# A change to a kernel

A Trainium2 kernel in raw Bass. Each change is traced through the code before it is run; then its result is given, and at the end why.

## The inputs

From the reference program:

~~~python
D_MODEL = 1024
BATCH = 1
SEQ = 512
DEPTH = 1
CHUNK = 64
SSD_HEADS = 16
SSD_HEAD_DIM = 64
SSD_INNER = SSD_HEADS * SSD_HEAD_DIM
SSD_GROUPS = 2
SSD_STATE = 128
SSD_CONV = 4
SSD_SCAN_CHUNK = CHUNK
CONV_DIM = SSD_INNER + 2 * SSD_GROUPS * SSD_STATE
SB_HEADS = 16
SB_HEAD_DIM = 64
SB_INNER = SB_HEADS * SB_HEAD_DIM
SB_BLOCK = 128
N_BRANCH = 2
IN_SIZES = (SSD_INNER, CONV_DIM, SSD_HEADS, SB_INNER, SB_INNER, SB_INNER, SB_INNER, N_BRANCH * D_MODEL)
IN_COLS = sum(IN_SIZES)
EPS = 1e-6
NSA_HEADS = 8
NSA_KV_GROUPS = 2
NSA_HEAD_DIM = 64
CMP_LEN = 32
CMP_STRIDE = 16
CMP_HIDDEN = 128
SLC_LEN = 64
N_SELECT = 16
WINDOW = 512
Q_BLOCK = 128
FORCE_SCORE = 1e4
HGRN_HEADS = 4
HGRN_KEY_DIM = 128
HGRN_VAL_DIM = 128
HGRN_CHUNK = 64
D_FF = -(-8 * D_MODEL // (3 * 256)) * 256
RMS_EPS = 1e-6
NSA_WIDTH = NSA_HEADS * NSA_HEAD_DIM
NSA_KV_WIDTH = NSA_KV_GROUPS * NSA_HEAD_DIM
HGRN_KEY_WIDTH = HGRN_HEADS * HGRN_KEY_DIM
HGRN_VAL_WIDTH = HGRN_HEADS * HGRN_VAL_DIM
def setup_inputs(seed=0):
    out = dict(first_inputs(seed))
    for name, value in second_inputs(seed + 1).items():
        if name != "x":
            out[name + "_2"] = value
    return out
def setup_inputs(seed=0):
    import zlib
    import numpy as np
    out = dict(_drawn_inputs(seed))
    spreads = {}
    factors = {'b_gate': 8.0,
     'd_skip': 2.67,
     'norm_mix_2': 6.008,
     'q_norm_2': 8.0,
     'k_norm_2': 8.0,
     'cmp_pos_k_2': 3.506,
     'hgrn_lb_logits_2': 3.363,
     'hgrn_o_norm_2': 8.0,
     'norm_ffn_2': 16.727,
     'cmp_pos_v_2': 6.54}
    for name, (base, spread) in spreads.items():
        noise = np.random.default_rng([zlib.crc32(name.encode()), seed]).standard_normal(out[name].shape)
        drawn = base * np.exp(spread * noise) if base else spread * noise
        out[name] = jnp.asarray(drawn.astype(out[name].dtype))
    for name, factor in factors.items():
        out[name] = (out[name] * factor).astype(out[name].dtype)
    return out
~~~

## The kernel

This version passes the check below. Parts that the changes do not touch are left out, as marked.

~~~python
from contextlib import ExitStack
import numpy as np
import concourse.bass as bass
from concourse import mybir
ALU = mybir.AluOpType
ACT = mybir.ActivationFunctionType
AX = mybir.AxisListType
F32 = mybir.dt.float32
F32R = mybir.dt.float32r
BF16 = mybir.dt.bfloat16
U8 = mybir.dt.uint8
P = 128
T = 512
D = 1024
NT = T // P
# ... lines 16 to 18 left out
HD = 64
# ... lines 20 to 24 left out
SH = 16
# ... lines 26 to 43 left out
def weave(*streams, weights=None):
    ends = [np.arange(1, len(s) + 1) for s in streams]
    if weights:
        ends[0] = np.cumsum(weights)
    keyed = [((ends[n][i] - 0.5) / ends[n][-1], n, i, x) for n, s in enumerate(streams) for i, x in enumerate(s)]
    return [x for *_, x in sorted(keyed, key=lambda k: k[:3])]
def plan():
    blocks, tiles, steps = [], [], []
    def tile(kind, i):
        tiles.append((kind, i))
        return len(tiles) - 1
# ... lines 55 to 61 left out
    def token(w, col, kind, half, src, k0=0, kn=NK):
# ... lines 63 to 89 left out
    for row in normed(["x"], gap=1):
        steps += row[::-1] if row[-1][0] != "turn" else row
    steps.append(("small", "dt", tile("dt_t", 0)))
    for j in range(XC // 2):
        block_ = feature("w_in", [(XBC0 + 256 * j, 256)], [("xbc", 2 * j), ("xbc", 2 * j + 1)], "AA")
        if j == 1:
            block_ = weave(block_, [("dt", i) for i in range(3)])
        steps += block_
        if j == 0:
            steps.append(("smallturn", "dt", tile("dt", 0)))
        if j == 2:
            steps.append(("ssd_decay",))
        if j >= 1:
            steps.extend([("xturn", 2 * j - 2), ("xturn", 2 * j - 1)])
    kq = []
    for name, c0 in (("k", K0), ("q", Q0)):
        for j in range(4):
            kq += feature("w_in", [(c0 + 256 * j, 256)], [(name, 2 * j), (name, 2 * j + 1)], "AA")
    steps += weave([("ssd", c, part) for c in range(NT) for part in range(5)], kq)
    for half in range(2):
# ... lines 110 to 116 stand in the diff
    steps += weave([("sb", u) for u in range(SH * NT)], gs)
    steps += [("sb", SH * NT + i) for i in range(SB_LAG + 1)]
    for j in range(4):
        steps += feature("w_in", [(ZS0 + 256 * j, 256)], [("z_sb", 2 * j), ("z_sb", 2 * j + 1)], "AA")
    for c in range(NK):
        steps += feature("gate_sb", [(G0 + D + P * c, P), (P * c, P)], [("gate2", c), ("y_sb", c)], "AB")
    for c in range(NK):
        steps.append(("merge", c))
# ... lines 125 to 127 left out
    steps += out1[:-8] + last_block(out1[-8:], rows_[:7])
    steps += kv[:2] + [("positions",)] + rows_[7] + kv[2:4] + rows_[8] + kv[4:5] + rows_[9] + kv[5:6] + rows_[10] + kv[6:]
    steps += feature("w_in_2", [(KC0, 256)], [("kcv", 0), ("kcv", 1)], "AA")
    steps.append(("pos",))
    qn = token("w_in_2", 0, "qn", 0, "A")
    steps += qn[:8] + last_block(qn[8:], normed(["qk"], ()))
    steps.append(("small", "gates", tile("gates_t", 0)))
    head = lambda h: feature("w_in_2", [(HQ0 + P * h, P), (HF0 + P * h, P)], [("hq", h), ("hf", h)], "AA")
    steps += weave([("compress", i) for i in range(4)] + [("qkturn", i, tile("turn_qk", i)) for i in range(6)], head(0))
    steps.append(("smallturn", "gates", tile("gates", 0)))
    steps += weave([("cmp", qt, i) for qt in range(NT) for i in range(3)], token("w_in_2", HI0, "hi", 0, "A"))
# ... lines 139 to 152 left out
        for half in range(2):
# ... lines 154 to 204 left out
    bank, before = {}, {}
# ... lines 206 to 211 left out
        before[g] = last.get(bank[g])
# ... lines 213 to 250 left out
def plan_splits():
# ... lines 252 to 257 left out
    for s in STEPS:
# ... lines 259 to 266 left out
        if s[0] == "gemm":
            b = BLOCKS[s[1]]
            for j, k in sliced(b, s[2]):
                ts = [j] if b["form"] == "token" else range(NT)
                need[s[1], j, k] = max(last[b["srcs"][j], t, b["kb"] + k] for t in ts)
# ... lines 272 to 278 left out
class Columns:
    def __init__(self, spans):
        self.spans, self.width = {}, 0
        for name, n in spans:
            self.spans[name] = slice(self.width, self.width + n)
            self.width += n
    def at(self, name):
        return self.spans[name]
# ... lines 287 to 297 stand in the diff
LAST_DOWN = len(TILES) - 8
MERGE_AFTER = max(n for n, b in enumerate(BLOCKS) if b["w"] == "gate_sb")
TURNS = [s for s in SPLITS if s[0] in ("turn", "nsa")]
def block_of(kind):
# ... lines 302 to 305 left out
T_READY = [sum(s[0] == "tile" for s in PRODUCTS[:p + 1]) for p in range(len(PRODUCTS))]
def emit(nc, dram, spill, out):
    ctx = ExitStack()
    with ctx:
        def sb(name, shape, dt=F32):
            return ctx.enter_context(nc.sbuf_tensor(name, shape, dt))
        def sem(name):
            return ctx.enter_context(nc.semaphore(name))
        wraw = [sb(f"wraw{i}", [P, PIECE]) for i in range(2)]
        whi = [sb(f"whi{i}", [P, BLK], F32R) for i in range(2)]
        wlo = [sb(f"wlo{i}", [P, BLK], F32R) for i in range(2)]
        swraw = sb("swraw", [P, NK * 24])
        sw2 = sb("sw2", [P, NK * 48], F32R)
        halves_of_small = lambda cols: sw2[:, 0:2 * NK * cols].rearrange("p (a b c) -> p a b c", b=2, c=cols)
        small_by_chunk = lambda cols: swraw[:, 0:NK * cols].rearrange("p (a c) -> p a c", c=cols)
        a_hi, a_lo = sb("a_hi", [P, NK, T], F32R), sb("a_lo", [P, NK, T], F32R)
        b_hi, b_lo = sb("b_hi", [P, NK, T], F32R), sb("b_lo", [P, NK, T], F32R)
        ACTS = {"A": (a_hi, a_lo), "B": (b_hi, b_lo)}
        cst = sb("cst", [P, CST.width])
# ... lines 325 to 338 stand in the diff
            if len(shape) == 3:
                v = v.rearrange("p (a b c) -> p a b c", b=shape[1], c=shape[2])
            return v
        used = [0]
# ... lines 343 to 347 left out
        ident = cst[:, CST.at("ident")]
# ... lines 349 to 354 left out
        identb = cstb[:, CSTB.at("ident")]
        strict = cstb[:, CSTB.at("strict")]
        after = cstb[:, CSTB.at("after")]
        def V(name, i=0, n=1):
            a = VEC.at(name).start
            return vec[:, a + i:a + i + n]
# ... lines 361 to 366 left out
        xdd = mem(56, [D])
        sc = mem(60, [2, P])
        ee = mem(61, [2, 4, P])
# ... lines 370 to 375 stand in the diff
        craw = mem(0, [2, T])
        cacc = mem(48, [2, T])
        csig = mem(52, [2, T])
# ... lines 379 to 396 left out
        qt_ = mem(8, [NT, 512])
        kcf = mem(48, [2, T])
        kc2 = mem(24, [2, 2, T])
# ... lines 400 to 405 stand in the diff
        cpT = mem(10, [NT, 2, P])
        vcd = mem(14, [2, 4, HD])
        hid = mem(52, [2, 2, 32])
# ... lines 409 to 413 left out
        np_ = [mem(kb, [2, T]) for kb in (24, 28, 60)]
# ... lines 415 to 418 left out
        hset = [[mem(kb, [T]) for kb in kbs] for kbs in ((72, 74, 76, 78), (4, 6, 8, 78))]
        hqk = [[mem(kb, [T]) for kb in kbs] for kbs in ((80, 86), (84, 82))]
# ... lines 421 to 447 left out
        s_w = [sem(f"s_w{i}") for i in range(2)]
        s_sw = sem("s_small_weights")
        s_cst, s_ident = sem("s_constants"), sem("s_identity")
        s_tri, s_hg = sem("s_decays_spread"), sem("s_hgrn_gated")
        s_x = [sem(f"s_x{t}") for t in range(NT)]
        s_row = {name: sem("s_row_" + name) for name in ROWS}
        s_yz, s_spill, s_back = sem("s_gated"), sem("s_residual_stored"), sem("s_residual_back")
        s_kc2, s_pos, s_posr = sem("s_kc_spread"), sem("s_positions_hidden"), sem("s_positions_read")
        s_hi, s_lo = sem("s_weights_hi"), sem("s_weights_lo")
        s_shi, s_slo = sem("s_small_hi"), sem("s_small_lo")
        s_blk, s_tile = sem("s_block_used"), sem("s_tile_summed")
        s_end = {"V": sem("s_tile_read_v"), "S": sem("s_tile_read_s")}
        s_split = sem("s_chunk_split")
        s_round = sem("s_chunk_rounded")
        s_sg = sem("s_sigmoid")
        s_conv, s_csig, s_cx = sem("s_conv"), sem("s_conv_sigmoid"), sem("s_conv_silu")
        s_aux = sem("s_aux_summed")
        s_auxend = {"V": sem("s_aux_read_v"), "S": sem("s_aux_read_s")}
        s_ss, s_rec, s_rt, s_norm = sem("s_squares"), sem("s_mean"), sem("s_root"), sem("s_normed")
        s_dt, s_dte, s_ex = sem("s_dt"), sem("s_dt_exp"), sem("s_decays")
        s_xd = sem("s_x_dt")
# ... lines 469 to 475 stand in the diff
        s_out = sem("s_stored")
        s_hid4, s_hidz = sem("s_hidden_repeated"), sem("s_hidden_zero")
        s_late, s_hc = sem("s_late_constants"), sem("s_hgrn_constants")
        s_hid, s_gelu, s_kc, s_kct, s_kcr, s_vcd = (sem("s_hidden"), sem("s_gelu"), sem("s_kc"), sem("s_kc_turned"),
                                                    sem("s_kc_read"), sem("s_vc_ready"))
        s_cqk, s_cs, s_ce, s_cp, s_ctr, s_cpt = (
            sem("s_cmp_logits"), sem("s_cmp_shifted"), sem("s_cmp_exp"), sem("s_cmp_weights"), sem("s_cmp_turned"),
            sem("s_cmp_wT"))
        s_nqk, s_nmx, s_np, s_nw, s_ntr, s_npt, s_npv, s_nm = (
            sem("s_nsa_logits"), sem("s_nsa_max"), sem("s_nsa_exp"), sem("s_nsa_weights"), sem("s_nsa_turned"),
            sem("s_nsa_wT"), sem("s_nsa_summed"), sem("s_nsa_out"))
        s_nf, s_pads = sem("s_nsa_factors"), sem("s_nsa_pads_zero")
        s_hlb, s_hlev = sem("s_lower"), sem("s_hgrn_operands")
# ... lines 489 to 494 left out
        def width(n):
            return BLOCKS[n]["kn"] * sum(c for _, c in BLOCKS[n]["spans"])
        def piece(n, i):
            return slice(PIECE * i, min(PIECE * i + PIECE, width(n)))
# ... lines 499 to 511 left out
        def end_sem(kind):
            who, n = end_of(kind)
            return s_end[who], n
# ... lines 515 to 523 left out
        def _(sp):
            by_token = lambda ap: ap.rearrange("(a p) d -> p a d", p=P)
            for t in range(NT):
                if t == 2:
                    sp.dma_start(cst[:, :], dram["cst"]).then_inc(s_ident, 16)
                    sp.dma_start(rows["x"], dram["norm_pre"]).then_inc(s_row["x"], 16)
                sp.dma_start(xt[:, t, :], by_token(dram["x"])[:, t, :]).then_inc(s_x[t], 16)
            sp.dma_start(swraw[:, 0:NK * SH], dram["w_dt"]).then_inc(s_sw, 16)
            for n in range(NB):
# ... lines 533 to 544 left out
                if n == LATE:
                    sp.wait_ge(s_pv, SH * NT)
# ... lines 547 to 570 left out
            for half in range(2):
                for t in range(NT):
                    sp.wait_ge(*ended(LAST_DOWN + 4 * half + t))
# ... lines 574 to 577 left out
        def _(pe):
            def mm(o, lhsT, rhs, start, stop, **kw):
                return nc.tensor.matmul(o, lhsT, rhs, start=start, stop=stop, **kw)
# ... lines 581 to 623 left out
            def turn(name, t, half, g):
                src = {"x": xt, "y": xs, "mix": xn, "hgrn": mixt, "ffn": xn}[name]
                if (name, t, half) == ("x", 0, 0):
                    pe.wait_ge(s_ident, 16)
# ... lines 628 to 643 left out
            def small_turn(kind, g, cols):
                pe.wait_ge(*end_sem(kind + "_t"))
# ... lines 646 to 665 left out
            def compress(i):
# ... lines 667 to 687 left out
                if i == 3:
                    pe.wait_ge(s_norm, norm_no("kc", 0))
                    nc.tensor.transpose(bank[4][:, 0:32], kcn[0:32, :], ident[0:32, 0:32]).then_inc(s_kct, 1)
# ... lines 691 to 712 left out
            def nsa(u):
# ... lines 714 to 751 left out
                if u < UNITS:
# ... lines 753 to 761 left out
                    if kend <= 256:
                        ps = bank[BANK_LOGITS + u % 2][:, 0:2 * kend].rearrange("p (a b) -> p a b", b=kend)
                        mm(ps, qT[:, r, P * qt:P * qt + P], kpad[g][:, :, 0:kend], True, False)
                        mm(ps[:, :, kend - P:kend], identb, after.unsqueeze(1).to_broadcast([P, 2, P]), False, True)                            .then_inc(s_nqk, 2)
                    else:
                        for b in range(2):
                            ps = nsa_logits(u, b)
                            mm(ps, qT[:, r, P * qt:P * qt + P], kpad[g][:, b, 0:kend], True, False)
                            mm(ps[:, kend - P:kend], identb, after, False, True).then_inc(s_nqk, 1)
# ... lines 771 to 822 left out
            def ssd_decay():
# ... lines 824 to 826 left out
                mm(ps[:, 64:128], ones, adt, True, True).then_inc(s_aux, 1)
            def ssd(c, part):
# ... lines 829 to 846 left out
                if part < 4:
                    pe.wait_ge(s_cst, 32)
                    ps = free_aux(("decay", c, part))
                    mm(ps[:, :], identb, after.unsqueeze(1).to_broadcast([P, 4, P]), True, False)
                    n = 4 * c + part
                    pe.wait_ge(s_tri, n + 1)
                    mm(ps[:, :], ones_r, b_hi[:, n % 4, :], False, False)
                    mm(ps[:, :], ones_r, b_lo[:, n % 4, :], False, True).then_inc(s_aux, 1)
                    if part >= 1:
                        y_diag(part - 1)
                if part == 4:
                    if c > 0:
                        pe.wait_ge(s_st, 2 * c)
                        for g in range(2):
                            ps = free_aux(("y_off", c, g))
                            mm(ps[:, :], bct[:, 2 + g, ts], state[:, g, :], True, True).then_inc(s_aux, 1)
                    y_diag(3)
                    if c < NT - 1:
                        pe.wait_ge(s_xd, 2 * c + 2)
                        for g in range(2):
                            ps = free_aux(("state", c, g))
                            mm(ps[:, :], btok[:, c, P * g:P * g + P], xdd[:, 512 * g:512 * g + 512], True, True)\
                                .then_inc(s_aux, 1)
            def stick(u):
                if u < SH * NT:
                    h, qt = divmod(u, NT)
                    kend = P * (qt + 1)
# ... lines 874 to 885 stand in the diff
                    pe.wait_ge(s_wgt, v + 1)
                    if v >= 1:
                        pe.wait_ge(s_wT, v)
                    for kb in range(v % NT + 1):
                        last = nc.tensor.transpose(bank[BANK_WT][:, P * kb:P * kb + P], sb_w[:, v % 3, P * kb:P * kb + P], ident)
                    last.then_inc(s_tr, 1)
                v = u - SB_LAG - 1
                if 0 <= v < SH * NT:
                    h, qt = divmod(v, NT)
                    pair = slice(P * (h // 2), P * (h // 2) + P)
# ... lines 896 to 898 left out
                    for kb in range(qt + 1):
                        last = mm(bank[BANK_O][:, P * (v % 4):P * (v % 4) + P], vt[:, kb, pair],
                                  sb_wT[:, v % 2, P * kb:P * kb + P], kb == 0, kb == qt)
                    last.then_inc(s_pv, 1)
            for s in STEPS:
# ... lines 904 to 907 left out
                if s[0] == "small":
                    small_block(s[1], s[2], SH if s[1] == "dt" else 24)
# ... lines 910 to 934 left out
        def _(act):
# ... lines 936 to 941 left out
            def round_weights(n, i):
# ... lines 943 to 948 left out
                A(whi[n % 2][:, cols], wraw[i][:, 0:cols.stop - cols.start], ACT.Copy).then_inc(s_hi, 1)
            def round_small(kind):
# ... lines 951 to 955 left out
                A(halves_of_small(cols)[:, :, 0, :], small_by_chunk(cols), ACT.Copy).then_inc(s_shi, 1)
# ... lines 957 to 971 left out
            def tile(g):
# ... lines 973 to 977 left out
                if kind == "xbc":
                    if i >= 2:
                        act.wait_ge(s_conv, i - 1)
                    A(craw[:, i % 2, :], ps[:, :], ACT.Copy).then_inc(s_end["S"], 1)
# ... lines 982 to 989 left out
                if kind in ("z_sb", "ff_up"):
# ... lines 991 to 993 left out
                    A(b_hi[:, c, :], tt[:, p % 2, :], ACT.Copy).then_inc(s_tround, 1)
                if kind == "kv":
# ... lines 996 to 999 left out
                    A(vpad[:, i[0], :, P:P + HD], src[:, :, 1, HD:P], ACT.Copy).then_inc(s_end["S"], 1)
                if kind == "qn":
                    A(qt_[:, i[0], :], ps[:, :], ACT.Copy).then_inc(s_end["S"], 1)
                if kind == "kcv":
                    A(kcf[:, i, :], ps[:, :], ACT.Copy).then_inc(s_end["S"], 1)
                    if i == 1:
                        act.wait_ge(*ended(g))
                        for g_ in range(NG):
                            for later in range(2):
                                act.dma_start(kc2[HD * later:HD * later + HD, :, g_, 0:T - later],
                                              kcf[HD * g_:HD * g_ + HD, :, later:T]).then_inc(s_kc2, 16)
                if kind == "hi":
                    A(hit[:, i[0], :], ps[:, :], ACT.Copy).then_inc(s_end["S"], 1)
                if kind == "k":
                    A(kf[:, i, :], ps[:, :], ACT.Copy).then_inc(s_end["S"], 1)
                if kind == "q":
                    A(qf[:, i, :], ps[:, :], ACT.Copy).then_inc(s_end["S"], 1)
                if kind == "v":
                    t, half = i
                    A(vt[:, t, 512 * half:512 * half + 512], ps[:, :], ACT.Copy).then_inc(s_end["S"], 1)
                if kind == "out1":
                    t, half = i
# ... lines 1022 to 1024 left out
                    link(A(sgt[:, 0, :], ps[:, :], ACT.Square, accum_out=sso[:, 2 * t + half:2 * t + half + 1]))
# ... lines 1026 to 1031 left out
            def norm(name, t):
# ... lines 1033 to 1041 left out
                if name == "y":
                    for g in range(2):
                        cols = slice(512 * g, 512 * g + 512)
                        last = A(junk[:, t, cols], src[:, t, cols], ACT.Square, accum_out=nss[name][:, 2 * t + g:2 * t + g + 1])
                    last.then_inc(s_ss, 1)
                elif name in SQUARED:
                    A(junk[:, t, :], src[:, t, :], ACT.Square, accum_out=nss[name][:, t:t + 1]).then_inc(s_ss, 1)
            def turn(name, t, half, g):
# ... lines 1050 to 1055 stand in the diff
                    act.wait_ge(s_qk, u + 1)
                    if u >= 2:
                        act.wait_ge(s_wgt, u - 1)
                    ps = bank[BANK_LOGITS + u % 2]
                    f0 = 516 * (u % 2)
                    if u < 2:
# ... lines 1062 to 1067 stand in the diff
                    act.wait_ge(s_tr, v + 1)
                    if v >= 2:
                        act.wait_ge(s_pv, v - 1)
                    A(sb_wT[:, v % 2, 0:kend], bank[BANK_WT][:, 0:kend], ACT.Copy).then_inc(s_wT, 1)
            def dt_part(i):
                if i == 1:
                    act.wait_ge(s_dte, 1)
                    A(t64[1], t64[1], ACT.Exp).then_inc(s_ex, 1)
                    A(aexp, V("a_log", 0, SH), ACT.Exp).then_inc(s_ex, 1)
# ... lines 1077 to 1082 left out
            def compress(i):
# ... lines 1084 to 1091 left out
                if i == 3:
                    act.wait_ge(s_kct, 1)
                    A(kcT, bank[4][:, 0:32], ACT.Copy, scale=V("k_norm", 0)).then_inc(s_kcr, 1)
            def cmp(qt, i):
# ... lines 1096 to 1098 left out
                if i == 2:
                    act.wait_ge(s_ctr, qt + 1)
                    A(cpT[:, qt, :, :], bank[5][:, 0:256].rearrange("p (a b) -> p a b", b=P), ACT.Copy).then_inc(s_cpt, 1)
            def nsa(u):
                def read_turned(v, b):
# ... lines 1104 to 1109 left out
                    if kend <= 256:
                        A(npT[:, :, 0:kend], bank[BANK_WT][:, 0:2 * kend].rearrange("p (a b) -> p a b", b=kend), ACT.Copy)                            .then_inc(s_npt, 2)
                    else:
                        A(npT[:, b, 0:kend], bank[BANK_WT][:, 0:kend], ACT.Copy).then_inc(s_npt, 1)
# ... lines 1114 to 1131 left out
            for s in STEPS:
                if s == ("apply", "x", NT - 1):
                    round_small("dt")
                if s[0] == "small":
# ... lines 1136 to 1144 left out
                    A(small_t[s[1]][0:cols, :], bank[BANK[s[2]]][0:cols, :], ACT.Copy).then_inc(s_end["S"], 1)
# ... lines 1146 to 1151 left out
                if s[0] == "pos":
                    round_small("gates")
                    act.wait_ge(s_pos, 1)
                    A(posr[0:1, :], bank[5][0:1, 0:2 * P], ACT.Copy).then_inc(s_posr, 1)
                if s[0] == "qkturn":
                    i, g = s[1:]
                    act.wait_ge(s_tile, DONE[g])
                    if i < 4:
                        A(qT[:, i, :], bank[BANK[g]][:, :], ACT.Copy, scale=V("q_norm")).then_inc(s_end["S"], 1)
# ... lines 1161 to 1186 left out
                if s[0] == "xturn":
# ... lines 1188 to 1190 left out
                    A(dst, bank[4 + AUX.slot(("xturn", c))][:, :].rearrange("p (a b) -> p a b", b=P), ACT.Copy)\
# ... lines 1192 to 1197 left out
                if s[0] == "ssd" and s[2] < 4:
# ... lines 1199 to 1203 left out
                        act.wait_ge(s_yd, n_ - 1)
                    for i in range(4):
                        col = SH * c + 4 * j + i
# ... lines 1207 to 1212 stand in the diff
                    c = s[1]
                    if c == 0:
                        act.wait_ge(*used_by_pe(MERGE_AFTER))
                        act.wait_ge(s_mg, NK)
                    A(a_hi[:, c, :], mg[:, c, :], ACT.Copy).then_inc(s_tround, 1)
        @block.vector
        def _(dve):
# ... lines 1220 to 1230 left out
            def rest_of_weights(n, i):
# ... lines 1232 to 1235 left out
                v.tensor_tensor(wlo[n % 2][:, cols], wraw[i][:, 0:cols.stop - cols.start], f32(whi[n % 2][:, cols]),
                                ALU.subtract).then_inc(s_lo, 1)
            def rest_of_small(kind):
                dve.wait_ge(s_shi, 1 if kind == "dt" else 2)
                cols = SH if kind == "dt" else 24
                v.tensor_tensor(halves_of_small(cols)[:, :, 1, :], small_by_chunk(cols), f32(halves_of_small(cols)[:, :, 0, :]),
                                ALU.subtract).then_inc(s_slo, 1)
# ... lines 1243 to 1262 left out
            def tile(g):
# ... lines 1264 to 1271 left out
                if kind == "z":
                    t, half = i
# ... lines 1274 to 1278 left out
                    dve.wait_ge(s_yz, 4 * half + t + 1)
                    dve.sem_inc(s_end["V"], 1)
# ... lines 1281 to 1286 left out
                        v.tensor_tensor(mg[:, i, :], ps[:, :], sg, ALU.mult).then_inc(s_end["V"], 1)
# ... lines 1288 to 1291 left out
                        dve.sem_inc(s_end["V"], 1)
# ... lines 1293 to 1295 left out
                    dve.sem_inc(s_end["V"], 1)
# ... lines 1297 to 1311 left out
                    dve.sem_inc(s_end["V"], 1)
# ... lines 1313 to 1316 left out
                if kind in ("out2", "down"):
                    t, half = i if kind == "out2" else (i[0], i[1][1])
# ... lines 1319 to 1322 left out
                    v.tensor_tensor(x, x, ps[:, :], ALU.add).then_inc(s_end["V"], 1)
# ... lines 1324 to 1327 left out
                    dve.sem_inc(s_end["V"], 1)
                if kind == "ff_up":
# ... lines 1330 to 1334 left out
                    dve.sem_inc(s_end["V"], 1)
                    dve.wait_ge(s_tround, p + 1)
                    v.tensor_tensor(b_lo[:, i[1], :], tt[:, p % 2, :], f32(b_hi[:, i[1], :]), ALU.subtract).then_inc(s_split, 1)
                if kind == "z_sb":
# ... lines 1339 to 1341 left out
                    if i == 0:
                        dve.wait_ge(s_tr, SH * NT)
                        dve.wait_ge(s_o, SH * NT)
                    link(v.tensor_tensor(sgt[:, k % 2, :], ps[:, :], sgt[:, k % 2, :], ALU.mult))
                    v.tensor_tensor(tt[:, p % 2, :], qf[:, i, :], sgt[:, k % 2, :], ALU.mult).then_inc(s_t, 1)
                    dve.wait_ge(s_t, T_READY[p])
                    dve.sem_inc(s_end["V"], 1)
                    dve.wait_ge(s_tround, p + 1)
                    v.tensor_tensor(b_lo[:, i, :], tt[:, p % 2, :], f32(b_hi[:, i, :]), ALU.subtract).then_inc(s_split, 1)
            def norm(name, t):
# ... lines 1352 to 1357 left out
                elif name in SQUARED:
                    dve.wait_ge(s_ss, sum(x[0] in SQUARED for x in NORMS[:norm_no(name, t)]))
# ... lines 1360 to 1412 left out
            def split_turned(s, dst, chunks, t, bank_):
# ... lines 1414 to 1416 left out
                v.tensor_tensor(lo[:, chunks, ts], bank_[:, :].rearrange("p (a b) -> p a b", b=P), f32(hi[:, chunks, ts]),
                                ALU.subtract).then_inc(s_split, 1)
# ... lines 1419 to 1421 left out
            def compress(i):
                if i == 0:
                    v.memset(hid, 0.0).then_inc(s_hidz, 1)
                    dve.wait_ge(s_gelu, 2)
                    for g in range(NG):
                        v.tensor_copy(hid4[:, g, :, :], hid[:, 1, g, :].unsqueeze(1).to_broadcast([P, 4, 32])).then_inc(s_hid4, 1)
# ... lines 1428 to 1436 left out
            def cmp(qt, i):
# ... lines 1438 to 1441 left out
                if i == 0:
# ... lines 1443 to 1451 left out
                    v.tensor_tensor(n3, n3, mx.unsqueeze(2).to_broadcast([P, NH, NCMP]), ALU.subtract).then_inc(s_cs, 1)
                if i == 1:
# ... lines 1454 to 1456 left out
                    if qt == 0:
                        dve.wait_ge(*end_sem("gates"))
                    link(v.tensor_tensor(sm, sm, gate, ALU.mult))
                    link(v.tensor_scalar(sm, sm, cmask[:, qt, 31:32], None, ALU.mult))
                    v.tensor_tensor(s3, s3, sm.unsqueeze(2).to_broadcast([P, NH, 32]), ALU.mult).then_inc(s_cp, 1)
# ... lines 1462 to 1549 left out
                    dve.sem_inc(s_end["V"], 1)
# ... lines 1551 to 1560 left out
            def dt_end():
                dve.wait_ge(s_ex, 3)
                link(v.tensor_tensor(dt_, t64[0], t64[1], ALU.add))
                v.scalar_tensor_tensor(adt.rearrange("p (a b) -> p a b", b=SH), dt_.rearrange("p (a b) -> p a b", b=SH),
                                       -1.0, aexp.unsqueeze(1).to_broadcast([P, NT, SH]), ALU.mult, ALU.mult).then_inc(s_dt, 1)
# ... lines 1566 to 1577 left out
                dve.sem_inc(s_auxend["V"], 1)
# ... lines 1579 to 1581 left out
            def ssd(c, part):
# ... lines 1583 to 1586 left out
                    dve.sem_inc(s_auxend["V"], 1)
                if part < 4:
                    dve.wait_ge(s_auxend["S"], AUX.ends[AUX.at[("decay", c, part)]][1])
                    e = ee[:, part % 2, :, :]
                    v.tensor_tensor(e, e, sc[:, part // 2, :].unsqueeze(1).to_broadcast([P, 4, P]), ALU.mult).then_inc(s_attn, 1)
                if part == 4:
# ... lines 1593 to 1598 left out
                            dve.sem_inc(s_auxend["V"], 1)
# ... lines 1600 to 1609 left out
                    if c < NT - 1:
                        for g in range(2):
# ... lines 1612 to 1616 left out
                            if c > 0:
                                ins = v.tensor_tensor(state[:, g, :], state[:, g, :], ps, ALU.add)
                            else:
                                ins = v.tensor_copy(state[:, g, :], ps)
# ... lines 1621 to 1630 stand in the diff
                        v.memset(zeros, 0.0).then_inc(s_zero, 1)
                        dve.wait_ge(s_zero, 1)
                        v.memset(zerob[:, :], 0.0).then_inc(s_zero, 1)
                    dve.wait_ge(s_sig, u + 1)
# ... lines 1635 to 1638 left out
                    v.tensor_tensor_scan(w[:, ::-1], fail[:, ::-1], zeros.to_broadcast([P, kend]), 1.0, ALU.mult, ALU.add)\
                        .then_inc(s_scan, 1)
                o = u - SB_LAG - 1
                if 0 <= o:
                    h, qt = divmod(o, NT)
                    rows_ = slice(HD * (h % 2), HD * (h % 2) + HD)
                    dve.wait_ge(s_pv, o + 1)
                    v.tensor_copy(qf[rows_, h // 2, P * qt:P * qt + P], bank[BANK_O][rows_, P * (o % 4):P * (o % 4) + P]).then_inc(s_o, 1)
            for s in STEPS:
# ... lines 1648 to 1653 left out
                if s[0] == "turn":
                    split_turned(s, FILLS[s[1]], slice(4 * s[3], 4 * s[3] + 4), s[2], bank[BANK[s[4]]])
# ... lines 1656 to 1660 left out
                if s[0] == "pos":
                    v.tensor_scalar(V("q_norm"), V("q_norm"), SCALE, None, ALU.mult)
                    v.tensor_tensor(lbs, V("lower", 0, 4), V("lower", 4, 4), ALU.subtract).then_inc(s_hlb, 1)
# ... lines 1664 to 1680 left out
                if s[0] == "hout":
                    read(s[1], LEVELS)
                if s[0] == "ssd_decay":
# ... lines 1684 to 1689 stand in the diff
                    c = s[1]
                    dve.wait_ge(s_tround, PRODUCTS.index(s) + 1)
                    v.tensor_tensor(a_lo[:, c, :], mg[:, c, :], f32(a_hi[:, c, :]), ALU.subtract).then_inc(s_split, 1)
        @block.gpsimd
        def _(pool):
            g_ = nc.gpsimd
            h16 = lambda ap: ap.rearrange("p (a b) -> p a b", b=HD)
            def decays(n):
# ... lines 1698 to 1700 left out
                    pool.wait_ge(s_aux, AUX.at[("decay", (n - 4) // 4, (n - 4) % 4)] + 1)
                for part_, a_ in ((b_hi, adt_hi), (b_lo, adt_lo)):
                    last = g_.tensor_tensor(part_[:, n % 4, :].rearrange("p (a b) -> p a b", b=P),
# ... lines 1704 to 1715 stand in the diff
                if s[0] == "ssd" and s[2] == 0:
                    c = s[1]
                    bc = lambda t: t[:, SH * c:SH * c + SH].unsqueeze(2).to_broadcast([P, SH, HD])
# ... lines 1719 to 1724 left out
                    g_.tensor_tensor(h16(xdt[:, c % 2, :]), h16(xs[:, c, :]), bc(dt_), ALU.mult).then_inc(s_xd, 1)
                    if 1 <= c:
                        pool.wait_ge(s_st, 2 * c)
                    if c < NT - 1:
                        g_.tensor_tensor(h16(xdd), h16(xs[:, c, :]), bc(dtend), ALU.mult).then_inc(s_pc, 1)
                        pool.wait_ge(s_pc, c + 1)
                    pool.wait_ge(s_xd, 2 * c + 1)
                    g_.tensor_tensor(h16(xs[:, c, :]), h16(xs[:, c, :]), V("d_skip", 0, SH).unsqueeze(2).to_broadcast([P, SH, HD]),
                                     ALU.mult).then_inc(s_xd, 1)
                if s[0] == "pos":
                    pool.wait_ge(s_norm, norm_no("mix", NT - 1))
                    g_.memset(vpad[:, :, :, HD:P], 0.0).then_inc(s_pads, 1)
                    g_.memset(kpad[0], 0.0).then_inc(s_pads, 1)
                    g_.memset(kpad[1], 0.0).then_inc(s_pads, 1)
                if s[0] == "nsa" and 1 <= s[1] <= UNITS:
                    u = s[1] - 1
                    w = np_[u % 3][:, :, 0:P * (u // NH + 1)]
                    pool.wait_ge(s_nf, u + 1)
                    g_.tensor_tensor(w, w, f2[:, 2 * (u % 2):2 * (u % 2) + 2].unsqueeze(2).to_broadcast(list(w.shape)), ALU.mult)\
                        .then_inc(s_nw, 1)
# ... lines 1745 to 1755 stand in the diff
def lay_out(x, norm_pre, w_in, b_gate, conv_w, conv_b, dt_bias, a_log, d_skip, ssd_norm, w_ssd_proj, w_sb_proj,
            w_out, norm_post, norm_mix_2, w_in_2, q_norm_2, k_norm_2, cmp_pos_k_2, cmp_pos_v_2, cmp_k_w1_2, cmp_k_w2_2,
            cmp_v_w1_2, cmp_v_w2_2, hgrn_lb_logits_2, hgrn_o_norm_2, w_out_2, norm_ffn_2, w_gate_up_2, w_down_2):
    order = np.arange(2 * NH * HD)
    order[:NH * HD] = order[:NH * HD].reshape(NG, 4, HD).transpose(1, 0, 2).reshape(-1)
    w = {"w_in": (w_in[0],), "gate_ssd": (w_in[0], w_ssd_proj[0]), "gate_sb": (w_in[0], w_sb_proj[0]), "w_out": (w_out[0],),
         "w_in_2": (w_in_2[0],), "w_out_2": (w_out_2[0][order],), "w_gate_up": (w_gate_up_2[0],), "w_down": (w_down_2[0],)}
    blk = np.zeros((NB, P, BLK), w_in.dtype)
    for n, b in enumerate(BLOCKS):
        src = w[b["w"]]
        parts = []
        for i, (c0, cn) in enumerate(b["spans"]):
            m = src[min(i, len(src) - 1)]
            parts.append(m[P * b["k0"]:P * (b["k0"] + b["kn"]), c0:c0 + cn].reshape(b["kn"], P, cn))
        joined = np.concatenate(parts, axis=2).transpose(1, 0, 2).reshape(P, -1)
        blk[n, :, :joined.shape[1]] = joined
    cols = lambda a: a.reshape(-1, P).T
    rows = lambda a: np.broadcast_to(a.reshape(1, -1), (P, a.size))
    vec = np.empty((P, VEC.width), x.dtype)
    conv = conv_w[0].reshape(TAPS, XC, P).transpose(2, 1, 0).reshape(P, XC * TAPS)
# ... lines 1776 to 1782 stand in the diff
        vec[:, VEC.at(name)] = v
    cst = np.empty((P, CST.width), np.float32)
    i, j = np.arange(P)[:, None], np.arange(P)[None, :]
    cst[:, CST.at("ident")] = i == j
    cst[:, CST.at("tri")] = i <= j
    cst[:, CST.at("ones")] = 1.0
    bf = mybir.dt.np(BF16)
    cstb = np.empty((P, CSTB.width), bf)
    cstb[:, CSTB.at("ident")] = i == j
    cstb[:, CSTB.at("strict")] = np.where(j < i, 0.0, NEG)
    cstb[:, CSTB.at("after")] = np.where(i <= j, 0.0, NEG)
    small = lambda m, c0, n: m[:, c0:c0 + n].reshape(NK, P, n).transpose(1, 0, 2).reshape(P, NK * n)
    w1 = lambda m: m[0].reshape(CL // 2, P, P).transpose(1, 0, 2).reshape(P, CL // 2 * P)
    cst2 = np.zeros((P, CST2.width), x.dtype)
    cst2[:, CST2.at("w2")] = np.concatenate([cmp_k_w2_2[0], cmp_v_w2_2[0]], axis=1)
    cst2[:, CST2.at("pos")] = np.concatenate([m[0].reshape(CL // 2, P).T for m in (cmp_pos_k_2, cmp_pos_v_2)], axis=1)
    cst2[:, CST2.at("one")] = 1.0
    cst2[:, CST2.at("heads")] = i // 32 == np.arange(4)[None, :]
    upto = np.where(j <= i, 0.0, NEG).astype(bf)
    token = np.arange(T).reshape(NT, P).T[:, :, None]
    ends = (CS * np.arange(32) + CL - 1)[None, None, :]
    cmask = np.where(ends <= token, 0.0, NEG).astype(np.float32)
    cmask[:, :, 31] = (token >= CL - 1)[:, :, 0]
    halves = np.zeros((P, 6, 256), np.float32)
    t = np.arange(T)
# ... lines 1808 to 1828 left out
~~~

## The check

Each version is built for the chip and then run in the instruction-level simulator with its race detector on. The run must end, and the outputs must be finite and agree with the reference within bounds. A version can fail by a data race, a semaphore race, a deadlock, NaN or inf, wrong values, a read of memory that it has not written, or a refusal by the build. The simulator fills memory that was never written with NaN and refuses most reads of bytes that still belong to an earlier tile.

## Change 1, to the kernel above

~~~diff
--- before.py
+++ after.py
@@ -110,7 +110,7 @@
         steps += token("w_in", Z0 + 512 * half, "z", half, "A")
     vs = token("w_in", V0, "v", 0, "A") + token("w_in", V0 + 512, "v", 1, "A")
     ys = normed(["y"])
-    steps += weave(sum(ys, []), vs[:24]) + vs[24:]
+    steps += weave(sum(ys, []), vs[:24]) + vs[24:28] + [("stack",)] + vs[28:]
     gs = []
     for c in range(NK):
         gs += feature("gate_ssd", [(G0 + P * c, P), (P * c, P)], [("gate", c), ("y_ssd", c)], "AB")
@@ -287,11 +287,11 @@
 CST = Columns([("ident", P), ("tri", P), ("ones", P)])
 CSTB = Columns([("ident", P), ("strict", P), ("after", P)])
 VEC = Columns([("b_gate", 16), ("conv_w", 48), ("conv_b", 12), ("dt_bias", 16), ("a_log", 16), ("d_skip", 16),
-               ("q_norm", 1), ("k_norm", 3), ("lower", 8), ("half", 2),
+               ("q_norm", 1), ("k_norm", 3), ("lower", 8),
                ("fold_dt", SH), ("fold_gates", 24)])
 CST2 = Columns([("w2", 2 * HD), ("pos", CL), ("heads", 4), ("one", 64)])
 CMASK0 = 484
-ARENA = 22528
+ARENA = 24576
 STAT = 628
 BANK_LOGITS, BANK_WT, BANK_O = 4, 6, 7
 LATE = min(n for n, b in enumerate(BLOCKS) if TILES[b["tiles"][0]][0] == "z_sb") + 1
@@ -325,14 +325,12 @@
         cstb = sb("cstb", [P, CSTB.width], BF16)
         vec = sb("vec", [P, VEC.width])
         zerob = sb("zerob", [P, 2], BF16)
-        spare = sb("spare", [P, 2048])
-        qz = spare[:, 0:2 * T].rearrange("p (a b) -> p a b", b=T)
-        vpad = spare[:, 0:NT * 6 * HD].rearrange("p (a b c) -> p a b c", b=2, c=3 * HD)
         stat = sb("stat", [P, STAT])
         arena = sb("arena", [P, ARENA])
-        def mem(kb, shape):
+        rounded_arena = nc.alloc_sbuf_tensor_at("rounded_arena", [P, ARENA], F32R, offset=nc.sbuf_base - 4 * ARENA)
+        def mem(kb, shape, of=arena):
             n = int(np.prod(shape))
-            v = arena[:, int(kb * 256):int(kb * 256) + n]
+            v = of[:, int(kb * 256):int(kb * 256) + n]
             assert kb * 256 + n <= ARENA, (kb, shape)
             if len(shape) == 2:
                 v = v.rearrange("p (a b) -> p a b", b=shape[1])
@@ -370,6 +368,14 @@
         ytmp = mem(65, [2, 512])
         kf = mem(72, [NK, T])
         qf = mem(0, [NK, T])
+        q_hilo = mem(88, [2, T], rounded_arena)
+        k_lo = mem(92, [2, T], rounded_arena)
+        def k_hihi(h):
+            i = h // 2
+            kb = (30, 28, 30)[h] if h < 3 else 72 + 2 * (i - 1) if h % 2 else 28 if i == 2 else 72 + 2 * (i - 3)
+            return mem(kb, [T], rounded_arena)
+        def head_rows(h):
+            return slice(HD * (h % 2), HD * (h % 2) + HD), slice(HD * (1 - h % 2), HD * (1 - h % 2) + HD)
         vt = mem(32, [NT, D])
         junks = {"x": mem(0, [NT, D]), "y": mem(52, [NT, D])}
         rows = {"x": mem(64, [D]), "y": mem(48, [D]), "mix": mem(80, [D]), "ffn": mem(0, [D])}
@@ -400,6 +406,7 @@
         w1 = [mem(56, [CL // 2, P]), mem(72, [CL // 2, P])]
         qn_ = mem(32, [NT, 4, P])
         qT = mem(40, [4, T])
+        vpad = mem(88, [NT, 2, 3 * HD])
         kpad = [mem(64, [2, T]), mem(0, [2, T])]
         sq_ = mem(52, [512])
         cs_ = [mem(8 + i, [NH, 32]) for i in range(2)]
@@ -469,7 +476,7 @@
         s_attn, s_yd, s_y, s_st = sem("s_ssd_attn"), sem("s_y_diag"), sem("s_y_read"), sem("s_state")
         s_qk, s_sig, s_scan, s_wgt = sem("s_logits"), sem("s_sb_sigmoids"), sem("s_sb_products"), sem("s_sb_weights")
         s_tr, s_wT, s_pv, s_o = sem("s_sb_turned"), sem("s_sb_wT"), sem("s_sb_summed"), sem("s_sb_out")
-        s_qz = sem("s_query_padded")
+        s_khi, s_klo, s_kz = sem("s_stacks_rounded"), sem("s_stacks_rest"), sem("s_stacks_zero")
         s_t, s_tround, s_mg = sem("s_product"), sem("s_product_rounded"), sem("s_merged")
         s_res, s_zero = sem("s_residual"), sem("s_zero")
         s_vc, s_ac, s_pc = sem("s_vector_chain"), sem("s_scalar_chain"), sem("s_pool_chain")
@@ -874,12 +881,15 @@
                     if u >= 2:
                         pe.wait_ge(s_sig, u - 1)
                     if qt == 0:
-                        pe.wait_ge(s_qz, h + 1)
+                        pe.wait_ge(s_khi, 3 * (h + 1))
+                        pe.wait_ge(s_klo, 2 * (h + 1))
                     ps = bank[BANK_LOGITS + u % 2]
                     if u == 0:
                         pe.wait_ge(*end_sem("v"))
                         need_split(max(SPLITS.index(x) for x in SPLITS if x[:2] == ("turn", "y")) + 1)
-                    mm(ps[:, 0:kend], qz[:, h % 2, P * qt:P * qt + P], kf[:, h // 2, 0:kend], True, False)
+                    queries = q_hilo[:, h % 2, P * qt:P * qt + P]
+                    mm(ps[:, 0:kend], queries, k_hihi(h)[:, 0:kend], True, False)
+                    mm(ps[:, 0:kend], queries, k_lo[:, h % 2, 0:kend], False, False)
                     mm(ps[:, kend - P:kend], identb, strict, False, True).then_inc(s_qk, 1)
                 v = u - SB_LAG
                 if 0 <= v < SH * NT:
@@ -1050,6 +1060,17 @@
                 act.wait_ge(s_tile, DONE[g])
                 A(ACTS[FILLS[name]][0][:, 4 * half:4 * half + 4, P * t:P * t + P],
                   bank[BANK[g]][:, :].rearrange("p (a b) -> p a b", b=P), ACT.Copy).then_inc(s_round, 1)
+            def stack(h, i):
+                own, other = head_rows(h)
+                if h >= 2 and i == 0:
+                    act.wait_ge(s_qk, NT * (h - 1))
+                    act.wait_ge(s_klo, 2 * (h - 1))
+                if i == 0:
+                    A(k_hihi(h)[own, :], kf[own, h // 2, :], ACT.Copy).then_inc(s_khi, 1)
+                if i == 1:
+                    A(k_hihi(h)[other, :], kf[own, h // 2, :], ACT.Copy).then_inc(s_khi, 1)
+                if i == 2:
+                    A(q_hilo[own, h % 2, :], qf[own, h // 2, :], ACT.Copy).then_inc(s_khi, 1)
             def stick(u):
                 if u < SH * NT:
                     kend = P * (u % NT + 1)
@@ -1062,6 +1083,8 @@
                         act.wait_ge(s_zero, 1)
                     A(sb_sig[:, u % 2, 0:kend], ps[:, 0:kend], ACT.Sigmoid, scale=SCALE)
                     A(sb_fail[:, f0 + 512 - kend:f0 + 512], ps[:, 0:kend], ACT.Sigmoid, scale=-SCALE).then_inc(s_sig, 1)
+                    if u % NT < 3 and u // NT + 1 < SH:
+                        stack(u // NT + 1, u % NT)
                 v = u - SB_LAG
                 if 0 <= v < SH * NT:
                     kend = P * (v % NT + 1)
@@ -1207,6 +1230,10 @@
                         last = A(ee[:, j % 2, i, :], bank[4 + AUX.slot(key)][:, P * i:P * i + P], ACT.Exp,
                                  bias=acs_n[:, col:col + 1])
                     last.then_inc(s_auxend["S"], 1)
+                if s[0] == "stack":
+                    act.wait_ge(*end_sem("q"))
+                    for i in range(3):
+                        stack(0, i)
                 if s[0] == "sb":
                     stick(s[1])
                 if s[0] == "merge":
@@ -1621,10 +1648,21 @@
                             ins.then_inc(s_st, 1)
                             dve.wait_ge(s_st, 2 * c + g + 1)
                             dve.sem_inc(s_auxend["V"], 1)
+            def stack(h, i):
+                own, other = head_rows(h)
+                if i == 0:
+                    dve.wait_ge(s_khi, 3 * h + 1)
+                    v.tensor_tensor(k_lo[own, h % 2, :], kf[own, h // 2, :], f32(k_hihi(h)[own, :]), ALU.subtract).then_inc(s_klo, 1)
+                else:
+                    dve.wait_ge(s_khi, 3 * h + 3)
+                    v.tensor_tensor(q_hilo[other, h % 2, :], qf[own, h // 2, :], f32(q_hilo[own, h % 2, :]), ALU.subtract)\
+                        .then_inc(s_klo, 1)
             def stick(u):
                 if u < SH * NT:
                     kend = P * (u % NT + 1)
                     f0 = 516 * (u % 2)
+                    if u % NT in (1, 3) and u // NT + 1 < SH:
+                        stack(u // NT + 1, u % NT // 2)
                     if u == 0:
                         for i in range(2):
                             v.memset(sb_fail[:, 516 * i + 512:516 * i + 513], 1.0)
@@ -1684,6 +1722,11 @@
                     ssd_decay()
                 if s[0] == "ssd":
                     ssd(s[1], s[2])
+                if s[0] == "stack":
+                    dve.wait_ge(*end_sem("q"))
+                    dve.wait_ge(s_kz, 1)
+                    for i in range(2):
+                        stack(0, i)
                 if s[0] == "sb":
                     stick(s[1])
                 if s[0] == "merge":
@@ -1704,12 +1747,11 @@
                                             tri.unsqueeze(1).to_broadcast([P, 4, P]),
                                             f32(a_[:, 4 * n:4 * n + 4]).unsqueeze(2).to_broadcast([P, 4, P]), ALU.mult)
                 last.then_inc(s_tri, 1)
-            def pad_query(h):
-                if h >= 2:
-                    pool.wait_ge(s_qk, NT * (h - 1))
-                g_.tensor_scalar(qz[:, h % 2, :], qf[:, h // 2, :], V("half", h % 2), None, ALU.mult).then_inc(s_qz, 1)
             for s in STEPS:
                 if s[0] == "ssd_decay":
+                    pool.wait_ge(s_ident, 16)
+                    g_.tensor_scalar(mem(92, [2 * NT, P], rounded_arena), ident.unsqueeze(1).to_broadcast([P, 2 * NT, P]), 0.0, None,
+                                     ALU.mult).then_inc(s_kz, 1)
                     decays(0)
                 if s[0] == "ssd" and s[2] < 4 and 4 * s[1] + s[2] + 1 < 4 * NT:
                     decays(4 * s[1] + s[2] + 1)
@@ -1745,11 +1787,6 @@
                 if s[0] == "sb" and s[1] < SH * NT:
                     u = s[1]
                     kend = P * (u % NT + 1)
-                    if u == 0:
-                        pool.wait_ge(*end_sem("q"))
-                        pad_query(0)
-                    if u % NT == 0 and u // NT + 1 < SH:
-                        pad_query(u // NT + 1)
                     pool.wait_ge(s_scan, u + 1)
                     w = sb_w[:, u % 3, 0:kend]
                     g_.tensor_tensor(w, w, sb_sig[:, u % 2, 0:kend], ALU.mult).then_inc(s_wgt, 1)
@@ -1776,7 +1813,7 @@
     for name, v in dict(b_gate=cols(b_gate[0]), conv_w=conv, conv_b=cols(conv_b[0]),
                         dt_bias=rows(dt_bias[0]), a_log=rows(a_log[0]),
                         d_skip=rows(d_skip[0]),
-                        q_norm=np.tile(q_norm_2[0].reshape(HD, 1), (2, 1)), k_norm=np.tile(k_norm_2[0].T, (2, 1)), half=np.arange(P)[:, None] // HD == np.arange(2)[None, :],
+                        q_norm=np.tile(q_norm_2[0].reshape(HD, 1), (2, 1)), k_norm=np.tile(k_norm_2[0].T, (2, 1)),
                         fold_dt=(np.arange(P)[:, None] % SH == np.arange(SH)[None, :]),
                         fold_gates=(np.arange(P)[:, None] % 24 == np.arange(24)[None, :]),
                         lower=np.concatenate([cols(hgrn_lb_logits_2[0]), cols(hgrn_lb_logits_2[1])], axis=1)).items():
~~~

### Trace

1. The hunks in order.
   - plan: a `("stack",)` step goes between `vs[24:28]` and `vs[28:]`.
   - VEC loses `half` (2 columns). ARENA goes from 22528 to 24576 words (88 to 96 KiB).
   - `spare` (8 KiB) is removed, with `qz` and the old `vpad`. `rounded_arena` (F32R) is laid over `arena`. `mem` gains `of`.
   - New views are `q_hilo` at 88, `k_lo` at 92, `k_hihi(h)` at moving places, and `vpad` at 88.
   - Semaphore `s_qz` is replaced by `s_khi`, `s_klo`, `s_kz`.
   - PE: the fp32 logits matmul becomes two F32R matmuls plus the mask matmul.
   - ACT and DVE: each gains `stack(h, i)`, called at the stack step and inside `stick`.
   - Pool: zeroes 92..96 at `ssd_decay`, and `pad_query` is removed.
   - lay_out: `half` is removed.

2. Space. Growth is 2048 words in `arena`, and `spare` gives back 2048 words. `k_lo` ends at 92*256 + 1024 = 24576 = ARENA, so the assert holds. `vpad` is 4*2*192 = 1536 words, 88..94, the same shape as before.

3. Does `rounded_arena` lie exactly over `arena`? The offset is `nc.sbuf_base - 4 * ARENA`, taken straight after `arena` is allocated. If `sbuf_base` is the running end of allocation and 98304 bytes needs no padding, the two coincide. 98304 is a multiple of 4096, so ordinary padding adds nothing. The builder's meaning of that field is not printed, and the Trainium skill does not say.

4. Arithmetic. For h = 0, own rows are 0..63 and other rows are 64..127. `q_hilo` holds q_hi in own and q_lo in other. `k_hihi` holds k_hi in both halves, so matmul one gives q_hi·k_hi + q_lo·k_hi. `k_lo` holds the rest in own rows and zero in other rows, so matmul two adds q_hi·k_lo. Only lo·lo is dropped. Flags are start on the first, none on the second, stop on the mask. The mask goes to `kend-P:kend`, columns that the first matmul already started.

5. Are the other rows of `k_lo` written before PE reads them? Pool writes `mem(92, [8, 128])`, 1024 words over all 128 partitions, which is both slots. Slot h%2 always has the same own half, so the zeros survive. `ident` is ready by `pool.wait_ge(s_ident, 16)`. DVE waits for `s_kz` at 1 and PE waits for `s_klo`, which closes the order. At that time 88..96 has no other user, since the old arena ended at 88.

6. Operand legality.
   - ACT copies `kf[own]` to `k_hihi[other]`: 64 partitions starting at 0 or 64, with input and output starts differing. Likely nothing ties an output to its input's quadrant.
   - Both `stack` subtractions on DVE take two SBUF inputs from `own`, in one start quadrant, so the two-input hang condition is not met.
   - Pool touches only SBUF. Every writer of the F32R views writes through F32R.

7. Placement of `k_hihi`. h=0: 30, 1: 28, 2: 30, 3: 72, 4: 28, 5: 74, 6: 72, 7: 76, 8: 74, 14: 80, 15: 84. No two neighbouring heads share a place. `kf` chunk c is at 72+2c, so h=3 lands on chunk 0, whose sources are heads 0 and 1.

8. Is a place overwritten while in use? `stack(h, 0)` on ACT waits `s_qk >= 4(h-1)` and `s_klo >= 2(h-1)`, so heads 0..h-2 are through PE and through DVE's reads.
   - h=3: 8 and 4, heads 0 and 1 complete, chunk 0 free.
   - h=6: place 72, last user head 3; `s_qk >= 20` covers heads 0..4.
   - h=15: chunk 6, source heads 12 and 13; `s_klo >= 28` covers them.
   - h=4: place 28, last user head 1; 12 logits cover it.
   - h=2: place 30, last user head 0; 4 cover it.

   ACT's own earlier reads of those chunks are covered too: DVE's q_lo of head h-2 waits `s_khi >= 3(h-2)+3` before it posts the `s_klo` that ACT waits for.

9. The `q_hilo` and `k_lo` slots at head H. DVE writes `k_lo[own, H%2]` after `s_khi >= 3H+1`. ACT posts that only after `s_qk >= 4(H-1)`, so PE is done with head H-2. For H=1 no wait exists, but slot 1 is fresh. ACT's `q_hilo[own]` write follows the same wait, and `s_klo >= 2(H-1)` covers DVE's read of the old q_hi. DVE's q_lo waits `s_khi >= 3H+3`.

10. Counts. ACT posts 3 per head and DVE posts 2. Both `s_khi` and `s_klo` have one incrementing engine in queue order. PE at u=4h waits 3(h+1) and 2(h+1): 3 and 2 at u=0, 24 and 16 at u=28, 48 and 32 at u=60. DVE's `u % NT // 2` gives 0 at u%4=1 and 1 at u%4=3. Head 15 is built during u = 56..59. `u // NT + 1 < SH` stops it at u=60.

11. Deadlock? PE, ACT, DVE and Pool walk the same STEPS. DVE at u=4H-3 waits for ACT at u=4H-4. DVE at 4H-1 waits for ACT at 4H-2. PE at 4H waits for both, all earlier steps. ACT's new waits are for PE logits through head H-2 and DVE pieces that PE already required before unit 4(H-1). In the stack step ACT waits only for `end_sem("q")`, and DVE waits for ACT and pool. No cycle forms.

12. What stands at 28..32 when head 0 and head 1 are stacked? `xs`'s address is left out; its 16 KiB fits 16..32, which would make this token tile 3. Its last readers would be the `("turn", "y", 3, ...)` transposes. All of `sum(ys, [])` precedes the stack step, and ACT's own `turn` ran `act.wait_ge(s_tile, DONE[g])` for them. ACT's write then follows PE's reads.

13. Could `mg` share 28..32 during the SB weave? Its address is also left out. If it starts at 16, chunks 6 and 7 would be 28..32. Their products come near u = 48..63. Head 4's last use of 28 is u=19 and head 2's of 30 is u=11. DVE has by then waited `s_sig` past those units, and each follows `s_qk`, so that layout also holds.

14. `qf` in place. DVE writes head h's output into `qf[own, h//2]` after `s_pv`. PE's logits for h waited on all three `s_khi` pieces and both `s_klo` pieces, so the sources were read. The other head of the pair sits on the other 64 rows.

15. Are `kf` and `qf` complete before stacking? ACT and DVE both wait `end_sem("q")`. The k tiles precede the q tiles on ACT's queue and carry the same counting semaphore. Pool's removed wait guarded only `pad_query`; its remaining product waits for `s_scan`.

16. `vpad` now overlaps both `q_hilo` and `k_lo`. Pool's memset waits `norm_no("mix", NT - 1)`, after all sb units. ACT's kv writes follow `s_tile` from PE, whose logits matmuls came earlier and in order. Later loads into 72..88 are partly unprinted. The wait visible at LATE is for `s_pv >= 64`, past every read of `k_hihi`.

17. Weighing. No fault follows from the printed lines. The riskiest new access is the rewriting of `kf` chunks as `k_hihi`, closed by `act.wait_ge(s_klo, 2 * (h - 1))` together with the `s_qk` wait. What remains open is the alias tensor's acceptance by the build and the unprinted arena addresses. The forecast is that the version will pass.

Verdict before the run: it passes the check (chance of passing: 82 in 100).

### Result

The version passed the check. It also gave the right result on a Trainium2 chip.

## Why change 1 passed

A near version read memory that it had not written, or went out of bounds:

~~~text
RuntimeError: Attempt to read data for sbuf tensor rounded_arena_49 (id: 24) accessed memory that's potentially conflicting with
  - arena (line 311, 
~~~

From that version to this one:

~~~diff
--- before.py
+++ after.py
@@ -1750,5 +1750,7 @@
             for s in STEPS:
                 if s[0] == "ssd_decay":
-                    g_.memset(mem(92, [2, T]), 0.0).then_inc(s_kz, 1)
+                    pool.wait_ge(s_ident, 16)
+                    g_.tensor_scalar(mem(92, [2 * NT, P], rounded_arena), ident.unsqueeze(1).to_broadcast([P, 2 * NT, P]), 0.0, None,
+                                     ALU.mult).then_inc(s_kz, 1)
                     decays(0)
                 if s[0] == "ssd" and s[2] < 4 and 4 * s[1] + s[2] + 1 < 4 * NT:
~~~

The change lays two tensor names over one span of SBUF, `arena` (F32) and `rounded_arena` (F32R). The easiest place to break is the half of `k_lo` that no rounding writes: DVE fills only `k_lo[own, h % 2, :]`, while PE's second matmul reads all 128 partitions of `k_lo[:, h % 2, 0:kend]`.

The near version zeroed those bytes with `g_.memset(mem(92, [2, T]), 0.0)`, whose default view is `arena`. Its run stopped on a read through `rounded_arena` that potentially conflicts with `arena`. The message names neither the reading instruction nor the bytes; the `k_lo` matmul read is the likely one, since the zero fill is all that differs.

This version writes the same 1024 words per partition through `mem(92, [2 * NT, P], rounded_arena)`, as `ident` times 0.0 after `pool.wait_ge(s_ident, 16)`, so the source is loaded. DVE's `dve.wait_ge(s_kz, 1)` and PE's `s_klo` wait order it before the read. The printed writers of `q_hilo` and `k_hihi` also use the rounded name.

The rule, that for most reads the bytes read under one tensor name must last have been written under that name, comes from the message and the check's text, not from the Trainium skill. Both fills leave zero bytes, so the near version would likely be harmless on a chip; not run.

The trace in hindsight. The forecast was right. Steps 5 and 6 decided it: step 5 found Pool's fill of both `k_lo` slots over all partitions and its order through `s_kz` and `s_klo`, and step 6 added "Every writer of the F32R views writes through F32R". The trace never said that an `arena` write would be refused, and step 17 named the `kf` rewriting as the riskiest access instead.

Steps 12 and 13 rested on guessed addresses of `xs` and `mg`, and step 16 on loads partly left out. The result settles the doubt of step 17: the build accepts the alias tensor. The right result on the chip also supports its offset.

To carry over. When a change lays a second tensor name over the same SBUF bytes, check that every byte read under the new name, zero padding included, was last written under that name.
